# A change to a kernel

A Trainium2 kernel in raw Bass. Each change is traced through the code before it is run; then its result is given, and at the end why.

## The inputs

From the reference program:

~~~python
D_MODEL = 1024
BATCH = 1
SEQ = 1024
DEPTH = 2
DEC_BATCH = 8
DEC_SEQ = 1
PAST_LEN = 8192
PAGE_SIZE = 128
N_EVEN = (DEPTH + 1) // 2
N_ODD = DEPTH // 2
S5_WIDTH = D_MODEL // 2
S5_GROUP = 16
S5_GROUPS = S5_WIDTH // S5_GROUP
S5_STATE = 64
MLA_HEADS = 16
MLA_NOPE = 64
MLA_ROPE = 32
MLA_V = 64
MLA_Q_LORA = 384
MLA_KV_LORA = 256
MLA_THETA = 10000.0
MLA_SCALE = 1.0 / math.sqrt(MLA_NOPE + MLA_ROPE)
SWA_HEADS = 16
SWA_KV_HEADS = 4
SWA_HD = 64
SWA_GQ = SWA_HEADS // SWA_KV_HEADS
WINDOW = 128
ROT_DIM = SWA_HD // 4
ROPE_THETA = 500000.0
SWA_SCALE = 1.0 / math.sqrt(SWA_HD)
D_FF = 2816
CONV_W = 3
EPS = 1e-6
NEG = -1e30
Q_BLOCK = 128
EVEN_IN = S5_WIDTH + MLA_Q_LORA + MLA_KV_LORA + MLA_ROPE
EVEN_MIX = S5_WIDTH + MLA_HEADS * MLA_V
ODD_IN = (SWA_HEADS + 2 * SWA_KV_HEADS) * SWA_HD
ODD_MIX = SWA_HEADS * SWA_HD
kernel_name = 'hybrid_s5_mla_swa_convffn_step'
~~~

The reference program's inputs, by name, type and shape:

~~~text
x_prompt: float32 [1, 1024, 1024]
x_sample: float32 [8, 1, 1024]
page_table: int32 [8, 64]
state_s5_re: float32 [1, 8, 32, 64]
state_s5_im: float32 [1, 8, 32, 64]
cache_mla_ckv: float32 [1, 640, 128, 256]
cache_mla_krope: float32 [1, 640, 128, 32]
cache_swa_k: float32 [1, 8, 128, 4, 64]
cache_swa_v: float32 [1, 8, 128, 4, 64]
state_ffn_conv: float32 [2, 8, 2, 2816]
norm_mix: float32 [2, 1024]
norm_ffn: float32 [2, 1024]
final_norm: float32 [1024]
e_w_in: float32 [1, 1024, 1184]
e_s5_lam_re: float32 [1, 32, 64]
e_s5_lam_im: float32 [1, 32, 64]
e_s5_log_dt: float32 [1, 32]
e_s5_b_re: float32 [1, 32, 64, 16]
e_s5_b_im: float32 [1, 32, 64, 16]
e_s5_c_re: float32 [1, 32, 16, 64]
e_s5_c_im: float32 [1, 32, 16, 64]
e_s5_d: float32 [1, 512]
e_s5_w_glu: float32 [1, 512, 512]
e_s5_b_glu: float32 [1, 512]
e_q_norm: float32 [1, 384]
e_w_uq: float32 [1, 384, 16, 96]
e_kv_norm: float32 [1, 256]
e_w_uk: float32 [1, 256, 16, 64]
e_w_uv: float32 [1, 256, 16, 64]
e_w_out: float32 [1, 1536, 1024]
o_w_in: float32 [1, 1024, 1536]
o_sinks: float32 [1, 16]
o_w_out: float32 [1, 1024, 1024]
f_w_gate: float32 [2, 1024, 2816]
f_w_up: float32 [2, 1024, 2816]
f_conv_w: float32 [2, 3, 2816]
f_conv_b: float32 [2, 2816]
f_w_down: float32 [2, 2816, 1024]
~~~

## The kernel

This version passes the check below. Parts that the changes do not touch are left out, as marked.

~~~python
import math
from contextlib import ExitStack
import numpy as np
import concourse.bass as bass
from concourse import mybir
F32 = mybir.dt.float32
F32R = mybir.dt.float32r
I32 = mybir.dt.int32
ALU = mybir.AluOpType
ACT = mybir.ActivationFunctionType
AX = mybir.AxisListType.X
P = 128
D = 1024
KD = D // P
T = 1024
NS = 8
# ... lines 17 to 23 left out
PAGES = PAST // PAGE
# ... lines 25 to 27 left out
QL, KVL = 384, 256
H = 16
NOPE, ROPE, DV = 64, 32, 64
# ... lines 31 to 35 left out
MLA_SCALE = 1.0 / float(np.sqrt(NOPE + ROPE))
SWA_SCALE = 1.0 / float(np.sqrt(HD))
MAGIC = 12582912.0
class Chain:
    def __init__(self, eng, sem, start):
        self.eng, self.sem, self.n, self.local = eng, sem, start, 0
# ... lines 42 to 45 left out
    def settle(self):
        self.eng.wait_ge(self.sem, self.n)
    def link(self, ins):
        self.mark(ins)
        self.settle()
# ... lines 51 to 56 left out
class Slabs:
    def __init__(self, nc, sb, sem, ones):
        self.nc, self.ones = nc, ones
# ... lines 60 to 75 left out
    def split(self, pool, s, n, kc):
# ... lines 77 to 83 left out
        nc.gpsimd.tensor_tensor(self.lo[:, s, 0:kc, :], raw, hi.bitcast(F32),
                                ALU.subtract).then_inc(self.split_done[s], 1)
    def products(self, pe, s, n, kc, x_hi, x_lo, before=()):
# ... lines 87 to 99 left out
def build(nc, A, O):
    with ExitStack() as outer:
        def scope(ctx):
            def sb(name, shape, dt=F32):
                return ctx.enter_context(nc.sbuf_tensor("sb_" + name, shape, dt))
# ... lines 105 to 107 left out
        def sem(name):
            return outer.enter_context(nc.semaphore(name))
        osb, _ = scope(outer)
        const_in = sem("const_in")
        ones = osb("ones", [P, P])
        slabs = Slabs(nc, osb, sem, ones)
        ident = osb("ident", [P, P])
# ... lines 115 to 127 left out
        V = nc.vector
# ... lines 129 to 131 left out
        with nc.Block() as block:
            @block.sync
            def _(sp):
                sp.dma_start(ident[:, :], A["ident"]).then_inc(const_in, 16)
# ... lines 136 to 140 left out
            def _(dve):
                nc.vector.memset(ones[:, :], 1.0)
                nc.vector.memset(eps[:, :], EPS)
                for s in range(2):
                    dve.sem_inc(slabs.split_done[s], 1)
                    dve.sem_inc(slabs.mm_done[s], 1)
                    dve.sem_inc(slabs.free[s], 1)
# ... lines 148 to 159 left out
        def norm_dve(dve, i, m, x, gain, acc, sq):
            if gain is not None:
                dve.wait_ge(norm_hi, 8 * i + m + 1)
                V.scalar_tensor_tensor(out=lo(m), in0=x, scalar=gain, in1=hi(m).bitcast(F32),
                                       op0=ALU.mult, op1=ALU.subtract).then_inc(norm_lo, 1)
# ... lines 165 to 169 left out
        def norm_sums(pe, i, acc, dst, t):
# ... lines 171 to 173 left out
            nc.tensor.matmul(dst(t), ones[:, :], acc[:, t * TT:(t + 1) * TT], start=True, stop=True).then_inc(norm_sum, 1)
        def norm_roots(act, i, dst, width):
            for t in range(3):
                act.wait_ge(norm_sum, 3 * i + t + 1)
                nc.scalar.activation(rstd[:, t * TT:(t + 1) * TT], dst(t), ACT.Sqrt,
                                     scale=1.0 / width, bias=eps[:, 0:1]).then_inc(norm_root, 1)
# ... lines 180 to 209 left out
        with ExitStack() as ctx:
# ... lines 211 to 228 left out
            with nc.Block() as block:
                @block.sync
                def _(sp):
# ... lines 232 to 236 left out
                    for q in range(2, 10):
                        slabs.load(sp, q % 2, q // 2 + n0, KD, A["e_w_in"][tile(q)])
                        if q == 7:
                            sp.wait_ge(tab_done, 1)
                            sp.dma_start(kr_rot[:, :, :], A["rot_mla"][0:ROPE]).then_inc(kr_in, 16)
# ... lines 242 to 254 left out
                def _(pe):
                    def lat_sums(i, a, *ts):
                        pe.wait_ge(lat_added, (2, 3)[i])
                        for t in ts:
                            if t == 2:
                                pe.wait_ge(lat_root, 3 * i + 1)
                            nc.tensor.matmul(tot(t), ones[:, :], a[:, thirds[t]], start=True, stop=True).then_inc(lat_sum, 1)
# ... lines 262 to 273 left out
                def _(act):
                    ch = Chain(act, act_chain, chain_at["act"])
                    act.wait_ge(par_in, 16)
                    nc.scalar.activation(dtv, par[:, 2, :], ACT.Exp).then_inc(dt_done, 1)
                    act.wait_ge(th_done, 1)
                    nc.scalar.activation(mag, v1, ACT.Exp).then_inc(dt_done, 1)
# ... lines 280 to 289 left out
                    nc.scalar.copy(v3(z[:, tile(0), :]), slabs.out[:, 0, :, 0:TT]).then_inc(slabs.free[0], 1)
# ... lines 291 to 305 left out
                def _(dve):
# ... lines 307 to 352 left out
                    def scale(i, r, c0, cols, g0):
# ... lines 354 to 374 left out
                    dve.sem_inc(tab_done, 1)
# ... lines 376 to 426 left out
        sel = zsb("dec_sel", [P, H])
# ... lines 428 to 442 left out
        with ExitStack() as ctx:
# ... lines 444 to 467 left out
            with nc.Block() as block:
# ... lines 469 to 479 left out
                def _(pe):
                    MM = nc.tensor.matmul
# ... lines 482 to 571 left out
                def _(act):
                    ch = Chain(act, act_chain, chain_at["act"])
                    act.wait_ge(bt_done, 1)
                    for r in range(2):
                        nc.scalar.copy(bpow[:, 0, r, :, :].rearrange("p a b -> p (a b)"), bank[:, 4 + r, :]).then_inc(bt_ev, 1)
                    for m in range(4):
                        nc.scalar.copy(u4[:, m, :, :], z[:, m, 0:T].rearrange("p (c j) -> p j c", j=LC)).then_inc(u_ready, 1)
                    for l in range(1, LC):
                        b0 = (0, 6, 4, 6)[l]
                        act.wait_ge(wst_done, l)
                        for r in range(2):
                            nc.scalar.copy(wst[:, l - 1, r, :, :].rearrange("p a b -> p (a b)"), bank[:, b0 + r, :]).then_inc(wst_ev, 1)
# ... lines 584 to 594 left out
                def _(dve):
# ... lines 596 to 619 left out
                    over = lambda ap, n: ap.unsqueeze(1).broadcast_to((P, n, NTILE5, 32))
                    by32 = lambda ap, n: ap.unsqueeze(3).broadcast_to((P, n, NTILE5, 32))
# ... lines 622 to 628 left out
                    V.tensor_tensor(bpow[:, 1:LC, 0, :, :], ws(0, 3), ws(1, 3), ALU.subtract)
                    tt(bpow[:, 1:LC, 1, :, :], ws(2, 3), ws(3, 3), ALU.add)
                    dve.sem_inc(bpow_done, 3)
                    zb = [v.unsqueeze(2).broadcast_to((P, NTILE5, 32)) for v in (zr, zi)]
# ... lines 633 to 637 left out
                    V.tensor_tensor(czw[:, 0], t3(0), t3(1), ALU.subtract)
                    tt(t3(2), t3(2), t3(3), ALU.add)
                    ts(czw[:, 1], t3(2), -1.0, None, ALU.mult)
                    dve.sem_inc(cz_done, 1)
# ... lines 642 to 648 left out
                    V.tensor_tensor(ca[:, :, 1, :, :], ws(2, 4), ws(3, 4), ALU.subtract).then_inc(ca_done, 1)
                    dve.wait_ge(ca_done, 1)
                    def products_of_steps():
                        for l in range(LC):
                            dve.wait_ge(kt_done, l + 1)
                            m = V.tensor_tensor(kt[:, l], bank[:, 4 + l, :].rearrange("p (m c) -> p m c", m=4),
                                                blk[:, :].unsqueeze(1).broadcast_to((P, 4, P)), ALU.mult)
# ... lines 656 to 660 left out
                    for q in range(4):
# ... lines 662 to 679 left out
                        dve.sem_inc(s_read, 1)
                        ch.mark(V.tensor_tensor(w[2], w[2], w[3], ALU.subtract))
                        fourth = ch.n
                        for part, ready in ((0, third), (1, fourth)):
                            upto(ready)
                            for k in range(4):
                                m = V.tensor_tensor_scan(g[:, part, k, :], mag4[:, 4 * q + k:4 * q + k + 1].broadcast_to((P, NC5)),
# ... lines 687 to 697 left out
                        V.tensor_tensor(hh[:, q % 2, 0, :, 4:NC5 + 4], w[0], w[2], ALU.subtract)
                        upto(ch.n)
                        ch.link(V.tensor_tensor(hh[:, q % 2, 1, :, 4:NC5 + 4], w[1], w[3], ALU.add))
                        dve.sem_inc(h_done, 1)
# ... lines 702 to 705 left out
                    b8 = lambda v: v.unsqueeze(2).broadcast_to((P, NTILE5, NS))
                    for r, (zs, zo, a0, a1, op) in enumerate(((zr, zi, ar, ai, ALU.subtract), (zi, zr, ai, ar, ALU.add))):
# ... lines 708 to 715 left out
                    dve.sem_inc(hs_done, 1)
                    for r, (a0, a1, op) in enumerate(((zr, zi, ALU.subtract), (zi, zr, ALU.add))):
# ... lines 718 to 720 left out
                    dve.sem_inc(fin_done, 1)
# ... lines 722 to 757 left out
        HG, QK = 4, NOPE + ROPE
        with ExitStack() as ctx:
# ... lines 760 to 772 left out
            pv_done, o_done = sem("mla_pv"), sem("mla_o")
# ... lines 774 to 790 left out
            with nc.Block() as block:
                @block.sync
                def _(sp):
# ... lines 794 to 799 left out
                    sp.dma_start(sel[:, :], A["sel"]).then_inc(dec_w_in, 16)
                @block.gpsimd
                def _(pool):
                    with pool.Fori(0, 4) as gi:
                        for pr in range(NPAIR):
                            big = pr % 2
                            pool.wait_ge(rinv_done, gi * NPAIR + (pr + 1))
                            nc.gpsimd.tensor_tensor(diag[:, big], ident[:, :].unsqueeze(1).broadcast_to((P, 2, P)),
                                                    rinv[:, 2 * big:2 * big + 2].unsqueeze(2).broadcast_to((P, 2, P)),
                                                    ALU.mult).then_inc(diag_done, 1)
                @block.tensor
                def _(pe):
                    MM = nc.tensor.matmul
                    with pe.Fori(0, 4) as gi:
                        def queries(tile, b0):
                            for t in range(3):
                                for k in range(3):
                                    m = MM(bank[:, b0 + t, 0:TT], wq[:, k, tile * P:(tile + 1) * P],
                                           z[:, 4 + k, t * TT:(t + 1) * TT], start=k == 0, stop=k == 2)
                            m.then_inc(proj, 1)
                        def keys(tile, b0):
                            for t in range(2):
                                for k in range(2):
                                    m = MM(bank[:, b0 + t, :], wkv[:, k, tile * P:(tile + 1) * P],
# ... lines 824 to 836 left out
                        for v, b0 in enumerate((5, 6, 7, 0)):
                            if v == 1:
                                pe.wait_ge(dve_ev, gi * 5 + 3)
                            for half in range(2):
                                tok = slice((2 * v + half) * P, (2 * v + half + 1) * P)
                                for k in range(2):
                                    m = MM(bank[:, b0, half * 256:half * 256 + 256], z[:, 7 + k, tok],
                                           wkv[:, k, 2 * P:4 * P], start=k == 0, stop=k == 1)
                            m.then_inc(proj, 1)
                        def scores(u):
# ... lines 847 to 851 left out
                            for c0 in range(0, (qb + 1) * P, 512):
                                c1 = min((qb + 1) * P, c0 + 512)
                                m = MM(score(u)[:, c0:c1], qg[:, h, qb * P:(qb + 1) * P], kg[:, h, c0:c1], start=True, stop=True)
                            m.then_inc(s_done, 1)
                        def turn(u):
                            qd, big, hh, qb, h = unit(u)
                            pe.wait_ge(exp_done, gi * UNITS + (u + 2))
                            for b, b0, nb in batches(u):
                                if b >= 2:
                                    pe.wait_ge(t_ev, gi * NB + b)
                                for q in range(nb):
                                    m = nc.tensor.transpose(bank[:, 5 + b % 2, q * P:(q + 1) * P],
                                                            prob[big][:, hh, (b0 + q) * P:(b0 + q + 1) * P], ident[:, :])
                                m.then_inc(t_done, 1)
                        def values(pr):
# ... lines 867 to 870 left out
                            for kb in range(qb + 1):
                                for hh in range(2):
                                    MM(bank[hh * DV:(hh + 1) * DV, 7, big * 256:big * 256 + P],
# ... lines 874 to 876 left out
                            for hh in range(2):
                                m = MM(bank[hh * DV:(hh + 1) * DV, 7, big * 256 + P:big * 256 + 2 * P], ones[:, 0:DV],
                                       diag[:, big, hh, :], start=True, stop=True)
                            m.then_inc(pv_done, 1)
# ... lines 881 to 893 left out
                def _(act):
                    act.sem_inc(exp_done, 1)
                    act.sem_inc(t_ev, 1)
                    with act.Fori(0, 4) as gi:
                        act.wait_ge(proj, gi * NPROJ + 1)
                        nc.scalar.copy(split3(qraw[:, :]), bank[:, 0:3, 0:TT]).then_inc(act_ev, 1)
                        act.wait_ge(proj, gi * NPROJ + 2)
                        for hh in range(2):
                            m = nc.scalar.copy(split3(qg[0:NOPE, hh, :]), bank[hh * NOPE:(hh + 1) * NOPE, 3:6, 0:TT])
                        m.then_inc(act_ev, 1)
                        act.wait_ge(proj, gi * NPROJ + 5)
                        for hh in range(2):
                            m = nc.scalar.copy(split2(kg[0:NOPE, 2 + hh, :]), bank[hh * NOPE:(hh + 1) * NOPE, 3:5, :])
                        m.then_inc(act_ev, 1)
                        for v, b0 in ((1, 6), (3, 0)):
                            act.wait_ge(proj, gi * NPROJ + (6 + v))
                            nc.scalar.copy(vg[:, 2 * v:2 * v + 2, :], split2(bank[:, b0, :])).then_inc(act_ev, 1)
                        def exponential(u):
# ... lines 912 to 915 left out
                            nc.scalar.activation(prob[big][:, hh, 0:(qb + 1) * P], score(u), ACT.Exp, scale=MLA_SCALE,
                                                 bias=nmx[:, u % 4:u % 4 + 1],
                                                 accum_out=rs[:, qd % 2, 2 * big + hh:2 * big + hh + 1]).then_inc(exp_done, 1)
                        def turned(u):
                            qd, big, hh, qb, _ = unit(u)
                            if qd >= 2:
                                act.wait_ge(pv_done, gi * NPAIR + (2 * (qd - 2) + big + 1))
                            for b, b0, nb in batches(u):
                                act.wait_ge(t_done, gi * NB + (b + 1))
                                nc.scalar.copy(probT[big][:, qd % 2, hh, b0:b0 + nb, :],
# ... lines 926 to 932 left out
                def _(dve):
                    ch = Chain(dve, dve_chain, chain_at["dve"])
                    dve.sem_inc(o_done, 1)
                    V.tensor_copy(kg[NOPE:QK, :, :], z[0:ROPE, 9, 0:T].unsqueeze(1).broadcast_to((ROPE, HG, T)))
# ... lines 937 to 940 left out
                    with dve.Fori(0, 4) as gi:
# ... lines 942 to 961 left out
                        def maximum(u):
# ... lines 963 to 967 left out
                            ch.link(V.tensor_reduce(mx[:, c], s, AX, ALU.max))
                            V.tensor_scalar(nmx[:, c], mx[:, c], -MLA_SCALE, None, ALU.mult).then_inc(mx_done, 1)
                        def inverse(pr):
                            big = pr % 2
                            dve.wait_ge(exp_done, gi * UNITS + (last_of(pr) + 2))
                            V.reciprocal(rinv[:, 2 * big:2 * big + 2],
                                         rs[:, pr // 2 % 2, 2 * big:2 * big + 2]).then_inc(rinv_done, 1)
                        def outputs(pr):
                            qd, big, _, qb, _ = unit(last_of(pr))
                            dve.wait_ge(pv_done, gi * NPAIR + (pr + 1))
# ... lines 978 to 995 left out
        UP, GP, HP = 16, 4, 32
        NU, CKS, CW = PAGES // UP, 3, KVL + ROPE
        NJ = CW // 32
        WU = NS * NU
        with ExitStack() as ctx:
            sb, ps = scope(ctx)
            page_row = sb("dec_page_row", [1, NS * PAGES], I32)
            ql, qr4 = sb("dec_ql", [P, 2, NS, H]), sb("dec_qr4", [P, NS, H])
            qall, qc = sb("dec_qall", [P, NS, KVL // 32, H]), sb("dec_qc", [P, 2, NJ, HP])
            cn = sb("dec_cn", [P, 2, NS, H])
            ck = sb("dec_ck", [P, CKS, UP, CW])
            ckT = sb("dec_ckT", [P, 2, UP, CW])
            flat = lambda c0, c1: z[:, c0:c1, :].rearrange("p a t -> p (a t)")
            prob = flat(0, 2)[:, 0:2 * UP * 32].rearrange("p (x t) -> p x t", x=2)
            probT = flat(2, 4)[:, 0:2 * UP * 32].rearrange("p (x t) -> p x t", x=2)
            o_all = flat(4, 6)[:, 0:NS * KVL].rearrange("p (n c) -> p n c", n=NS)
# ... lines 1012 to 1025 stand in the diff
                    page_row[0:1, w * UP + g * GP + pages[0]:w * UP + g * GP + pages[-1] + 1], engines=[kind], min_val=0,
                    max_val=POOL_PAGES - 1, skip_runtime_bounds_check_because="page numbers name pages of the pool")
                for q, page in zip(pages, numbers):
                    eng.dma_start(ck[:, w % CKS, g * GP + q, :], A["cache"][bass.ds(page, 1)].rearrange("a s c -> s (a c)")
                                  ).then_inc(page_in[(w % CKS) * 4 + g], 16)
            sp_pages, act_pages = (0, 1), (2, 3)
            def fetch_sp(sp, w):
                if w >= CKS:
                    sp.wait_ge(pv_done, w - CKS + 1)
                for g in range(4):
                    fetch(sp, mybir.EngineType.SP, w, g, sp_pages)
            def fetch_act(act, w):
                if w >= CKS:
                    act.wait_ge(pv_done, w - CKS + 1)
                for g in range(4):
                    fetch(act, mybir.EngineType.Activation, w, g, act_pages)
            with nc.Block() as block:
# ... lines 1043 to 1049 left out
                def _(pe):
                    MM = nc.tensor.matmul
                    pe.wait_ge(dec_w_in, 48)
                    for h in range(H):
                        for c in range(2):
                            m = MM(bank[:, 6, (c * H + h) * NS:(c * H + h + 1) * NS], wukT[:, h, c * P:(c + 1) * P],
                                   qs[0:NOPE, h, :], start=True, stop=True)
                    m.then_inc(pe_i, 1)
# ... lines 1058 to 1071 stand in the diff
                        pe.wait_ge(turned, 2 * w + half + 1)
                        if w >= 2 and half == 0:
                            pe.wait_ge(p_done, w - 1)
                        x, pages = w % 2, slice(half * UP // 2, (half + 1) * UP // 2)
                        for j in range(NJ):
                            for b in range(4):
                                m = MM(bank[quads[b], x, half * 256:half * 256 + 256], qc[quads[b], (w // NU) % 2, j, :],
                                       ckT[quads[b], x, pages, 32 * j:32 * j + 32], start=j == 0, stop=j == NJ - 1)
                        if half:
                            m.then_inc(s_done, 1)
# ... lines 1082 to 1087 stand in the diff
                            for g in range(4):
                                p = 4 * q + g
                                m = MM(bank[quads[g], 2 + x, 0:KVL], probT[:, x, 32 * p:32 * p + 32],
                                       ck[:, w % CKS, p, 0:KVL], start=q == 0, stop=q == GP - 1)
                        m.then_inc(pv_done, 1)
# ... lines 1093 to 1113 stand in the diff
                                   wuv[:, c, h * DV:(h + 1) * DV], olat[:, c, :, h], start=c == 0, stop=c == 1)
                    m.then_inc(pe_i, 1)
                by_block = lambda ap: ap.rearrange("p n (a j) h -> p a n j h", a=2)
                @block.scalar
                def _(act):
                    act.wait_ge(pages_in, 16)
                    for w in range(CKS):
                        fetch_act(act, w)
                    act.wait_ge(dve_i, 1)
                    for b in range(2, 4):
                        for j in range(4):
                            m = nc.scalar.copy(by_block(qall[quads[b]])[:, :, :, j, :], ql[quads[j]])
                    m.then_inc(q_copied, 1)
                    act.wait_ge(dve_i, 2)
                    for w in range(WU):
                        x, k = w % 2, slice(w % 2, w % 2 + 1)
                        act.wait_ge(mx_done, w + 1)
                        if w >= 2:
                            act.wait_ge(pt_done, w - 1)
                            act.wait_ge(o_ev, w - 1)
# ... lines 1134 to 1143 stand in the diff
                    for j in range(4):
                        V.tensor_copy(qr4[32 * j:32 * j + 32, :, :], qs[NOPE:QK, :, :].rearrange("p h n -> p n h"))
                    for c in range(2):
                        V.tensor_copy(cn[:, c], z[:, 7 + c, T:NT].unsqueeze(2).broadcast_to((P, NS, H)))
                    V.memset(qc[:, :, :, :], 0.0)
                    V.memset(m_all[:, :], NEG)
                    V.memset(l_all[:, :], 0.0)
                    V.memset(o_all[:, :, :], 0.0)
# ... lines 1152 to 1157 left out
                                m.then_inc(turned, 1)
                    turn(0, (0, 1))
                    dve.wait_ge(pe_i, 1)
                    ch.link(V.tensor_copy(ql[:, :, :, :], bank[:, 6, 0:2 * H * NS].rearrange("p (c h n) -> p c n h", c=2, h=H)))
                    dve.sem_inc(dve_i, 1)
                    for b in range(2):
                        for j in range(4):
# ... lines 1165 to 1178 stand in the diff
                    def maximum(w):
                        n, k = w // NU, slice(w % 2, w % 2 + 1)
                        old = m_all[:, n:n + 1]
                        dve.wait_ge(s_done, w + 1)
                        ch.link(V.tensor_reduce(cmax[:, 0:1], bank[:, w % 2, :], AX, ALU.max))
                        for b in range(1, 4):
                            V.tensor_copy(cmax[0:32, b:b + 1], cmax[quads[b], 0:1])
                        ch.link(V.tensor_copy(cmax[0:32, 4:5], m_all[0:32, n:n + 1]))
                        ch.link(V.tensor_reduce(mnew[0:32, :], cmax[0:32, :], AX, ALU.max))
                        for b in range(1, 4):
                            m = V.tensor_copy(mnew[quads[b], :], mnew[0:32, :])
                        ch.link(m)
                        V.tensor_tensor(drop[:, k], old, mnew[:, :], ALU.subtract)
                        V.tensor_scalar(nbias[:, k], mnew[:, :], -MLA_SCALE, None, ALU.mult).then_inc(mx_done, 1)
                        dve.wait_ge(mx_done, w + 1)
                        V.tensor_tensor(old, mnew[:, :], mnew[:, :], ALU.max)
                    def turn_prob(w):
                        dve.wait_ge(p_done, w + 1)
                        V.transpose(probT[:, w % 2, :], prob[:, w % 2, :]).then_inc(pt_done, 1)
                    def outputs(w):
                        n, k = w // NU, slice(w % 2, w % 2 + 1)
                        dve.wait_ge(pv_done, w + 1)
                        if w:
                            dve.wait_ge(o_ev, w)
                        V.scalar_tensor_tensor(out=l_all[:, n:n + 1], in0=l_all[:, n:n + 1], scalar=decay[:, k],
# ... lines 1204 to 1210 stand in the diff
                        if w + 1 < WU:
                            turn(w + 1, (0, 1))
                        if w:
                            outputs(w - 1)
                        maximum(w)
                        if w + 1 < WU:
                            turn(w + 1, (2,))
                        turn_prob(w)
# ... lines 1219 to 1248 stand in the diff
        ffn_small_in, ffn_c_done, ffn_act_done, ffn_a_done, ffn_ahi_done, ffn_alo_done = (
            sem("ffn_" + n) for n in ("small_in", "conv", "gelu", "a", "a_hi", "a_lo"))
        GROUPS = (6, 6, 5, 5)
        FFN_PAIRS = KF + 4 * len(GROUPS)
        a_hi, a_lo = at("ffn_a_hi", 16, [P, 6, NT], F32R), at("ffn_a_lo", 22, [P, 6, NT], F32R)
        g, c, u, a = (at("ffn_" + n, 28 + q, [P, NT + (2 if q == 0 else 0)], skip=32 if q else 0) for q, n in enumerate("gcua"))
# ... lines 1255 to 1302 left out
        def ffn_act(act, layer, n):
            k0 = layer * KF
            for gs in GROUPS:
                with act.Fori(0, gs) as ci:
# ... lines 1307 to 1312 left out
                    nc.scalar.copy(a_hi[:, bass.ds(ci, 1), :], a[:, :]).then_inc(ffn_ahi_done, 1)
                n, k0 = n + gs + KD // 2, k0 + gs
        def ffn_dve(dve, ch, layer, n, x, last):
            if layer == 0:
                dve.sem_inc(ffn_alo_done, 1)
# ... lines 1318 to 1321 left out
            for grp, gs in enumerate(GROUPS):
                base_n, k0 = ch.n, layer * KF + c0
                with dve.Fori(0, gs) as ci:
# ... lines 1325 to 1330 left out
                    dve.sem_inc(slabs.free[0], 1)
# ... lines 1332 to 1342 left out
                    dve.sem_inc(ffn_c_done, 1)
                    dve.wait_ge(slabs.mm_done[1], ci + (n + 2))
                    ch.link(V.tensor_tensor(v3(u[:, :]), v3(rstd), slabs.out[:, 1, :, 0:TT], ALU.mult))
                    dve.sem_inc(slabs.free[1], 1)
                    dve.wait_ge(ffn_act_done, ci + (k0 + 1))
                    ch.link(V.tensor_tensor(a[:, :], a[:, :], u[:, :], ALU.mult))
                    dve.sem_inc(ffn_a_done, 1)
                    dve.wait_ge(ffn_ahi_done, ci + (k0 + 1))
                    ch.link(V.tensor_tensor(a_lo[:, bass.ds(ci, 1), :], a[:, :],
                                            a_hi[:, bass.ds(ci, 1), :].bitcast(F32), ALU.subtract))
                    dve.sem_inc(ffn_alo_done, 1)
# ... lines 1354 to 1397 left out
        def out_parts(act, src, p, n):
# ... lines 1399 to 1401 left out
            for k in range(4):
                nc.scalar.copy((mA_hi, mB_hi)[p % 2][:, k, :], src(k)).then_inc(part_hi, 1)
        def out_rests(dve, src, p, p0):
            for k in range(4):
                dve.wait_ge(part_hi, p0 + 4 * p + k + 1)
                V.tensor_tensor((mA_lo, mB_lo)[p % 2][:, k, :], src(k), (mA_hi, mB_hi)[p % 2][:, k, :].bitcast(F32),
                                ALU.subtract).then_inc(part_lo, 1)
# ... lines 1409 to 1425 left out
        with ExitStack() as ctx:
# ... lines 1427 to 1433 left out
            with nc.Block() as block:
# ... lines 1435 to 1455 left out
                def _(pe):
# ... lines 1457 to 1461 left out
                    for q in range(12):
                        slabs.products(pe, q % 2, n_in + q // 2, KD, hi, lo, hooks[q] if q < 2 else ())
                        if q in (6, 8):
                            for v in ((0, 1), (2, 3))[q // 8]:
# ... lines 1466 to 1471 left out
                                for w in range(4):
                                    m = nc.tensor.transpose(extra[:, v % 2, w * P:(w + 1) * P],
                                                            z1[:, 10 + w % 2, (2 * v + w // 2) * P:(2 * v + w // 2 + 1) * P],
                                                            ident[:, :])
                                m.then_inc(vt_done, 1)
                @block.scalar
                def _(act):
# ... lines 1479 to 1488 left out
                    for v in range(4):
                        act.wait_ge(vt_done, v + 1)
                        nc.scalar.copy(vn[:, 2 * v:2 * v + 2, :].rearrange("p a b -> p (a b)"), extra[:, v % 2, :]).then_inc(vt_ev, 1)
                @block.vector
                def _(dve):
# ... lines 1494 to 1510 left out
                    for q in range(12):
# ... lines 1512 to 1515 left out
                        dve.sem_inc(slabs.free[q % 2], 1)
# ... lines 1517 to 1524 left out
        with ExitStack() as ctx:
            sb, ps = scope(ctx)
            sb("swa_fence", [P, 28 * NT])
            sinks = sb("sinks", [P, H])
# ... lines 1529 to 1548 left out
            pv_done, o_ev = sem("swa_pv_done"), sem("swa_o_ev")
            units = [(s, p, half) for s in range(2) for p in range(2) for half in range(2)]
# ... lines 1551 to 1556 left out
            with nc.Block() as block:
                @block.sync
                def _(sp):
# ... lines 1560 to 1571 left out
                    with sp.Fori(0, 3) as i:
                        for s in range(2):
                            sp.wait_ge(pv_done, i * UN + (4 * s + 6))
# ... lines 1575 to 1579 left out
                def _(pe):
                    MM = nc.tensor.matmul
                    pe.sem_inc(t_done, 4)
                    pe.sem_inc(pv_done, 2)
                    pe.wait_ge(mask_done, 1)
                    def scores(i, j):
                        s, p, half = units[j]
                        if p == 0 and half == 0:
                            pe.wait_ge(stage_in[s], i * 48 + 48)
                        pe.wait_ge(exp_done, i * UN + (j + 1))
                        mk = mask0_r[:, bass.ds(i, 1), :] if s == 0 else mask_r[:, :].unsqueeze(1)
                        b = [bank[:, 2 * (j % 2) + par, :] for par in range(2)]
                        for par in range(2):
                            MM(b[par].rearrange("p (a k) -> p a k", a=2), ident_r[:, :], mk.broadcast_to((P, 2, 2 * P)),
                               start=True, stop=False)
                        for a in range(2):
                            for par, rows in enumerate(par_rows):
                                m = MM(b[par][:, a * 2 * P:(a + 1) * 2 * P], q_s[rows, s, 4 * p + 2 * half + a, :],
                                       k_s[rows, s, p, :], start=False, stop=a == 1)
                        m.then_inc(s_done, 1)
                    def turn(i, j):
                        pe.wait_ge(prob_done, i * UN + (j + 1))
                        for kb in range(2):
                            pe.wait_ge([ta_ev, td_ev][kb], i * UN + (j + 1))
                            for a in range(4):
                                m = nc.tensor.transpose(bank[:, 4 + kb, a * P:(a + 1) * P],
                                                        prob[:, j % 2, a, kb * P:(kb + 1) * P], ident[:, :])
                            m.then_inc(t_done, 1)
                    def values(i, j):
                        s, p, half = units[j]
                        pe.wait_ge(ta_ev, i * UN + (j + 2))
                        pe.wait_ge(td_ev, i * UN + (j + 2))
                        pe.wait_ge(o_ev, i * UN + (j + 1))
                        for kb in range(2):
                            for par, rows in enumerate(par_rows):
                                d0 = p * P + par * HD
                                m = MM(bank[rows, 6 + j % 2, 0:2 * P], v_s[:, s, kb, d0:d0 + HD],
                                       probT[:, j % 2, kb, par * 2 * P:(par + 1) * 2 * P], start=kb == 0, stop=kb == 1)
                        m.then_inc(pv_done, 1)
# ... lines 1619 to 1635 left out
                def _(act):
                    act.sem_inc(exp_done, 2)
                    act.sem_inc(ta_ev, 1)
                    act.sem_inc(o_ev, 2)
                    def exponential(i, j):
                        act.wait_ge(mx_done, i * UN + (j + 1))
                        act.wait_ge(t_done, i * 2 * UN + (2 * j + 2))
                        for a in range(4):
                            nc.scalar.activation(prob[:, j % 2, a, :], bank[:, 2 * (j % 2) + a // 2, (a % 2) * 2 * P:(a % 2 + 1) * 2 * P],
                                                 ACT.Exp, scale=SWA_SCALE, bias=nm[:, j % 2, a:a + 1],
                                                 accum_out=rs[:, j % 2, a:a + 1])
                        nc.scalar.activation(es[:, j % 2, :], dsm[:, j % 2, :], ACT.Exp).then_inc(exp_done, 1)
                    def turned(i, j):
                        act.wait_ge(t_done, i * 2 * UN + (2 * j + 5))
                        act.wait_ge(pv_done, i * UN + (j + 1))
                        nc.scalar.copy(probT[:, j % 2, 0, :], bank[:, 4, :]).then_inc(ta_ev, 1)
                    def outputs(i, j):
                        s, p, half = units[j]
                        c0 = 4 * p + 2 * half
                        act.wait_ge(pv_done, i * UN + (j + 3))
                        nc.scalar.copy(mix1[:, c0:c0 + 2, bass.ds(i * 2 * P + s * P, P)],
                                       bank[:, 6 + j % 2, 0:2 * P].rearrange("p (a q) -> p a q", a=2)).then_inc(o_ev, 1)
# ... lines 1658 to 1672 left out
                def _(dve):
                    V = nc.vector
                    ch = Chain(dve, dve_chain, chain_at["dve"])
                    dve.sem_inc(td_ev, 1)
# ... lines 1677 to 1682 left out
                    def maximum(i, j):
                        s, p, half = units[j]
# ... lines 1685 to 1693 left out
                        V.tensor_tensor(heads(dsm), sink, heads(m4), ALU.subtract).then_inc(mx_done, 1)
# ... lines 1695 to 1702 left out
                    def turned(i, j):
                        dve.wait_ge(t_done, i * 2 * UN + (2 * j + 6))
                        dve.wait_ge(pv_done, i * UN + (j + 1))
# ... lines 1706 to 1729 left out
            NH = NS * H
            s_sb, snew, m_all, pn, es1, rin = (sb("dec1_" + n, [P, NH]) for n in ("s", "snew", "m", "pn", "es", "rin"))
# ... lines 1732 to 1736 left out
            with nc.Block() as block:
# ... lines 1738 to 1741 left out
                def _(pe):
                    MM = nc.tensor.matmul
# ... lines 1744 to 1757 left out
                    nc.tensor.transpose(bank[:, 2, 0:P], s_sb[:, :], ident[:, :]).then_inc(pe1, 1)
                    pe.wait_ge(dv1, 3)
                    MM(bank[:, 3, 0:P], ones[:, :], dg[:, :], start=True, stop=True).then_inc(pe1, 1)
                    pe.wait_ge(ac1, 1)
                    MM(bank[:, 4, 0:P], ones[:, :], s_sb[:, :], start=True, stop=True).then_inc(pe1, 1)
# ... lines 1763 to 1779 left out
                def _(dve):
# ... lines 1781 to 1796 left out
                    nh = lambda ap: ap.rearrange("p (n h) -> p n h", h=H)
# ... lines 1798 to 1800 left out
                    V.tensor_scalar(dg[:, :], ident[:, :], cm[:, 0:1], None, ALU.mult).then_inc(dv1, 1)
# ... lines 1802 to 1807 left out
                    V.tensor_tensor(nh(es1[:, :]), sink, nh(m_all[:, :]), ALU.subtract).then_inc(dv1, 1)
# ... lines 1809 to 1826 left out
        with ExitStack() as ctx:
# ... lines 1828 to 1834 left out
            with nc.Block() as block:
# ... lines 1836 to 1850 left out
                def _(pe):
# ... lines 1852 to 1856 left out
                    for t in range(3):
                        pe.wait_ge(norm_added, 7 * 4 + 7)
                        nc.tensor.matmul(end(t), ones[:, :], acc[:, thirds[t]], start=True, stop=True).then_inc(norm_sum, 1)
# ... lines 1860 to 1895 left out
def _rotary(width, rows, theta, positions, rotated=None):
    half = width // 2
# ... lines 1898 to 1903 left out
def _layout(I):
# ... lines 1905 to 1947 left out
    A["sel"] = np.tile(np.eye(2 * H, H, dtype=f), (4, 1))
# ... lines 1949 to 1992 left out
~~~

## The check

Each version is built for the chip and then run in the instruction-level simulator with its race detector on. The run must end, and the outputs must be finite and agree with the reference within bounds. A version can fail by a data race, a semaphore race, a deadlock, NaN or inf, wrong values, a read of memory that it has not written, or a refusal by the build. The simulator fills memory that was never written with NaN and refuses most reads of bytes that still belong to an earlier tile. The race detector takes semaphore waits and drains, with what follows from them, as order. Queue order serves between TensorE's matmuls and transposes, except in the row-tile case below; on another engine it does not order a compute instruction's write after an earlier compute instruction's read, whatever the distance. It also counts as data races, when nothing orders them, two engines on one PSUM bank and 32-partition quadrant, reads included; two matmuls from different row tiles of one tiling mode into one bank and quadrant; and two Pool instructions in which different Q7 cores both read or both write the same 16 partitions, the cores being counted from each operand's start partition. A wait on an engine's compute instruction covers its earlier compute instructions. Most reads of SBUF or PSUM bytes last written under another tensor's name are refused, padding included.

## Change 1, to the kernel above

~~~diff
--- before.py
+++ after.py
@@ -1012,14 +1012,13 @@
             m_all, l_all = sb("dec_m", [P, NS]), sb("dec_l", [P, NS])
             cmax, mnew = sb("dec_cmax", [P, 5]), sb("dec_mnew", [P, 1])
             nbias, drop, decay, rs = (sb("dec_" + n, [P, 2]) for n in ("nbias", "drop", "decay", "rs"))
-            top8, top, wts = sb("dec_top8", [NS, HP]), sb("dec_top", [NS, 4, HP]), sb("dec_w", [P, NS])
             lsel, rtot, olat = sb("dec_lsel", [P, NS, H]), sb("dec_rtot", [P, NS, H]), sb("dec_olat", [P, 2, NS, H])
             bank = ps("dec_bank", [P, 8, 512])
             page_in = [sem(f"dec_page_in{q}") for q in range(CKS * 4)]
-            pe_i, dve_i, act_i = sem("dec_pe_i"), sem("dec_dve_i"), sem("dec_act_i")
+            pe_i, dve_i = sem("dec_pe_i"), sem("dec_dve_i")
             q_ready, q_copied, turned, mx_done = sem("dec_q_ready"), sem("dec_q_copied"), sem("dec_turned"), sem("dec_mx")
             s_done, p_done, pt_done = sem("dec_s"), sem("dec_p"), sem("dec_pt")
-            pv_done, o_ev = sem("dec_pv"), sem("dec_o_ev")
+            pv_done, o_ev, own_done, own_ev = sem("dec_pv"), sem("dec_o_ev"), sem("dec_own"), sem("dec_own_ev")
             quads = [slice(32 * b, 32 * b + 32) for b in range(4)]
             def fetch(eng, kind, w, g, pages):
                 _, numbers = nc.values_load_multi_w_load_instructions(
@@ -1058,14 +1057,23 @@
                     pe.wait_ge(dve_i, 1)
                     for n in range(NS):
                         for half in range(2):
-                            MM(bank[0:H, n // 2, (n % 2) * KVL + half * P:(n % 2) * KVL + (half + 1) * P],
-                               cn[:, half, n, :], ident[:, :], start=True, stop=True)
-                            MM(bank[0:H, 7, n:n + 1], ql[:, half, n, :], z[:, 7 + half, T + n:T + n + 1],
+                            MM(bank[0:H, 3, n:n + 1], ql[:, half, n, :], z[:, 7 + half, T + n:T + n + 1],
                                start=half == 0, stop=False)
-                        m = MM(bank[0:H, 7, n:n + 1], qr4[0:ROPE, n, :], z[0:ROPE, 9, T + n:T + n + 1],
+                        m = MM(bank[0:H, 3, n:n + 1], qr4[0:ROPE, n, :], z[0:ROPE, 9, T + n:T + n + 1],
                                start=False, stop=True)
                     m.then_inc(pe_i, 1)
-                    pe.wait_ge(dve_i, 2)
+                    def own_values():
+                        for n in range(NS):
+                            for half in range(2):
+                                m = MM(bank[0:H, 4 + n // 2, (n % 2) * KVL + half * P:(n % 2) * KVL + (half + 1) * P],
+                                       cn[:, half, n, :], ident[:, :], start=True, stop=True)
+                        m.then_inc(own_done, 1)
+                    def blocks(n):
+                        pe.wait_ge(o_ev, NU * (n + 1))
+                        for half in range(2):
+                            m = MM(bank[:, 6, (half * NS + n) * H:(half * NS + n + 1) * H],
+                                   o_all[:, n, half * P:(half + 1) * P], sel[:, :], start=True, stop=True)
+                        return m
                     def scores(w, half):
                         if w % NU == 0 and half == 0:
                             pe.wait_ge(q_ready, w // NU + 1)
@@ -1082,6 +1090,8 @@
                     def values(w):
                         x = w % 2
                         pe.wait_ge(pt_done, w + 1)
+                        if w == 0:
+                            pe.wait_ge(own_ev, 1)
                         if w >= 2:
                             pe.wait_ge(o_ev, w - 1)
                         for q in range(GP):
@@ -1093,21 +1103,18 @@
                     scores(0, 0)
                     for w in range(WU):
                         scores(w, 1)
+                        if w == 0:
+                            own_values()
                         if w + 1 < WU:
                             scores(w + 1, 0)
                         values(w)
+                        if w % NU == 1 and w > NU:
+                            blocks(w // NU - 1)
+                    blocks(NS - 1)
                     pe.wait_ge(dve_i, 3)
-                    nc.tensor.transpose(bank[0:NS, 7, 0:P], m_all[:, :], ident[:, :]).then_inc(pe_i, 1)
+                    MM(bank[:, 7, 0:NS * H], ones[:, :], lsel.rearrange("p n h -> p (n h)"), start=True, stop=True
+                       ).then_inc(pe_i, 1)
                     pe.wait_ge(dve_i, 4)
-                    nc.tensor.transpose(bank[:, 5, 0:NS], top.rearrange("p a h -> p (a h)"), ident[0:NS, 0:NS]).then_inc(pe_i, 1)
-                    pe.wait_ge(dve_i, 5)
-                    MM(bank[:, 4, 0:NS * H], ones[:, :], lsel.rearrange("p n h -> p (n h)"), start=True, stop=True)
-                    for n in range(NS):
-                        for half in range(2):
-                            m = MM(bank[:, 0, (half * NS + n) * H:(half * NS + n + 1) * H],
-                                   o_all[:, n, half * P:(half + 1) * P], sel[:, :], start=True, stop=True)
-                    m.then_inc(pe_i, 1)
-                    pe.wait_ge(dve_i, 6)
                     for h in range(H):
                         for c in range(2):
                             m = MM(bank[(h % 2) * DV:(h % 2 + 1) * DV, 1, (h // 2) * NS:(h // 2 + 1) * NS],
@@ -1134,10 +1141,12 @@
                         nc.scalar.activation(prob[:, x, :], bank[:, x, :], ACT.Exp, scale=MLA_SCALE, bias=nbias[:, k],
                                              accum_out=rs[:, k])
                         nc.scalar.activation(decay[:, k], drop[:, k], ACT.Exp, scale=MLA_SCALE).then_inc(p_done, 1)
+                        if w == 0:
+                            act.wait_ge(own_done, 1)
+                            nc.scalar.copy(o_all[0:H, :, :].rearrange("p (a b) c -> p a (b c)", b=2), bank[0:H, 4:8, :]
+                                           ).then_inc(own_ev, 1)
                         if w >= 1 and w + CKS - 1 < WU:
                             fetch_act(act, w + CKS - 1)
-                    act.wait_ge(act_i, 1)
-                    nc.scalar.activation(wts[:, :], wts[:, :], ACT.Exp, scale=MLA_SCALE).then_inc(act_i, 1)
                 @block.vector
                 def _(dve):
                     ch = Chain(dve, dve_chain, chain_at["dve"])
@@ -1165,14 +1174,6 @@
                             m = V.tensor_copy(by_block(qall[quads[b]])[:, :, :, j, :], ql[quads[j]])
                     ch.mark(m)
                     turn(0, (2, 3))
-                    dve.wait_ge(pe_i, 2)
-                    ch.link(V.tensor_copy(m_all[0:H, :], bank[0:H, 7, 0:NS]))
-                    for b in range(1, 4):
-                        V.tensor_copy(m_all[quads[b], :], m_all[0:32, :])
-                    V.memset(l_all[0:H, :], 1.0)
-                    ch.link(V.tensor_copy(o_all[0:H, :, :].rearrange("p (a b) c -> p a (b c)", b=2), bank[0:H, 0:4, :]))
-                    dve.sem_inc(dve_i, 1)
-                    dve.wait_ge(q_copied, 1)
                     def queries(n):
                         V.tensor_copy(qc[:, n % 2, 0:NJ - 1, 0:H], qall[:, n, :, :])
                         V.tensor_copy(qc[:, n % 2, NJ - 1, 0:H], qr4[:, n, :]).then_inc(q_ready, 1)
@@ -1204,7 +1205,14 @@
                                                in1=rs[:, k], op0=ALU.mult, op1=ALU.add)
                         V.scalar_tensor_tensor(out=o_all[:, n, :], in0=o_all[:, n, :], scalar=decay[:, k],
                                                in1=bank[:, 2 + w % 2, 0:KVL], op0=ALU.mult, op1=ALU.add).then_inc(o_ev, 1)
+                    dve.wait_ge(q_copied, 1)
                     queries(0)
+                    dve.wait_ge(pe_i, 2)
+                    ch.link(V.tensor_copy(m_all[0:H, :], bank[0:H, 3, 0:NS]))
+                    for b in range(1, 4):
+                        V.tensor_copy(m_all[quads[b], :], m_all[0:32, :])
+                    ch.link(V.memset(l_all[0:H, :], 1.0))
+                    dve.sem_inc(dve_i, 1)
                     for w in range(WU):
                         if (w + 1) % NU == 0 and w + 1 < WU:
                             queries((w + 1) // NU)
@@ -1219,30 +1227,18 @@
                         if w + 1 < WU:
                             turn(w + 1, (3,))
                     outputs(WU - 1)
-                    ch.link(V.tensor_copy(cmax[:, 0:1], mnew[:, :]))
                     dve.wait_ge(o_ev, WU)
+                    ch.link(V.tensor_tensor(lsel[:, :, :], l_all[:, :].unsqueeze(2).broadcast_to((P, NS, H)),
+                                            sel[:, :].unsqueeze(1).broadcast_to((P, NS, H)), ALU.mult))
                     dve.sem_inc(dve_i, 1)
                     dve.wait_ge(pe_i, 3)
-                    ch.link(V.tensor_reduce(top8[:, :], bank[0:NS, 7, 0:P].rearrange("p (a h) -> p h a", a=4), AX, ALU.max))
-                    ch.link(V.tensor_copy(top[:, :, :], top8[:, :].unsqueeze(1).broadcast_to((NS, 4, HP))))
+                    nh = lambda ap: ap.rearrange("p (n h) -> p n h", h=H)
+                    ch.link(V.reciprocal(rtot[:, :, :], nh(bank[:, 7, 0:NS * H])))
+                    for c in range(2):
+                        m = V.tensor_tensor(olat[:, c], nh(bank[:, 6, c * NS * H:(c + 1) * NS * H]), rtot[:, :, :], ALU.mult)
+                    ch.link(m)
                     dve.sem_inc(dve_i, 1)
                     dve.wait_ge(pe_i, 4)
-                    V.tensor_tensor(wts[:, :], m_all[:, :], bank[:, 5, 0:NS], ALU.subtract).then_inc(act_i, 1)
-                    dve.wait_ge(act_i, 2)
-                    ch.link(V.tensor_tensor(l_all[:, :], l_all[:, :], wts[:, :], ALU.mult))
-                    V.tensor_tensor(lsel[:, :, :], l_all[:, :].unsqueeze(2).broadcast_to((P, NS, H)),
-                                    sel[:, :].unsqueeze(1).broadcast_to((P, NS, H)), ALU.mult)
-                    ch.link(V.tensor_tensor(o_all[:, :, :], o_all[:, :, :], wts[:, :].unsqueeze(2).broadcast_to((P, NS, KVL)),
-                                            ALU.mult))
-                    dve.sem_inc(dve_i, 1)
-                    dve.wait_ge(pe_i, 5)
-                    nh = lambda ap: ap.rearrange("p (n h) -> p n h", h=H)
-                    ch.link(V.reciprocal(rtot[:, :, :], nh(bank[:, 4, 0:NS * H])))
-                    for c in range(2):
-                        m = V.tensor_tensor(olat[:, c], nh(bank[:, 0, c * NS * H:(c + 1) * NS * H]), rtot[:, :, :], ALU.mult)
-                    ch.link(m)
-                    dve.sem_inc(dve_i, 1)
-                    dve.wait_ge(pe_i, 6)
                     V.tensor_copy(mixa[:, :, T:NT], bank[:, 1, 0:8 * NS].rearrange("p (a n) -> p a n", n=NS))
                     chain_at["dve"] = ch.n
         mid.close()
~~~

### Trace

1. Hunks in order.
 - Declarations: drops `top8`, `top`, `wts` and `act_i`; adds `own_done`, `own_ev`.
 - PE prologue: own scores move from bank 7 to bank 3. The own value transposes leave banks 0–3 for banks 4–7 in `own_values()`. New `blocks(n)` writes bank 6. `pe.wait_ge(dve_i, 2)` goes.
 - `values`: at w == 0, waits `own_ev` 1.
 - PE main loop: calls `own_values()` and `blocks`. The tail loses the transposes of `m_all` and `top`; the `lsel` product moves to bank 7.
 - ACT: copies banks 4–7 into `o_all[0:H]` at w == 0; the final Exp on `wts` goes.
 - DVE prologue: the `m_all`/`l_all`/`o_all` seed block leaves its place after `turn(0, (2, 3))`. `q_copied` and `queries(0)` now precede a shorter seed block.
 - DVE tail: weights removed; `lsel`, `rtot`, `olat` are taken directly.

2. Algebra of the dropped weights. `maximum` reduces the four quadrants and the old maximum into `mnew[0:32]`, then copies to `mnew[quads[b], :]`. The seed goes to every quadrant by `V.tensor_copy(m_all[quads[b], :], m_all[0:32, :])`. All four quadrants of a head therefore hold one maximum, and the removed weight was exp(0) = 1. `lsel` with `sel` (four tiled 32×16 identities) sums the quadrants, and rows 16–31 are multiplied by zero with finite values. The numbers survive.

3. Counts. PAGES is 8192/128 = 64, NU = 4, WU = 32. `w % NU == 1 and w > NU` gives w = 5, 9, …, 29, hence `blocks(0)` to `blocks(6)`, then `blocks(7)`. `blocks(0)` waits `o_ev` 4, which `values(5)` already required (w − 1 = 4). `blocks(6)` at w = 29 waits 28, again the value of `values(29)`. `blocks(7)` waits 32, posted by `outputs(31)` after `pv_done` 32. No cycle appears.

4. `dve_i`: 1 after `ql`, 2 after the seed, 3 after `lsel`, 4 after `olat`. PE waits 1, 3, 4; ACT waits 1, 2. `pe_i`: 1 `ql`, 2 own scores, 3 `lsel` product, 4 final product; DVE waits the same four. Each wait has its one increment, and `own_done`/`own_ev` each have one.

5. Is bank 3 shared unsafely? The DVE reads it after `pe_i` 2. PE next writes it in `values(1)`, behind `pt_done` 2, which the DVE posts after the linked seed block. Within the own scores the groups for n run one after another, so a later start clears only finished bits. Closed by `pt_done`.

6. Banks 4–7. The DVE's bank 6 read of `ql` is settled before `dve_i` 1, which PE waits for before anything else here. `own_values` writes, ACT waits `own_done`, and `values(0)` waits `own_ev`; `blocks` and the bank 7 product come later on PE. `olat` reads bank 6 after `pe_i` 3, which covers `blocks(7)`. Each block output is a single matmul with start, so clearing bits keeps earlier columns. The ACT copy reads 4 × 512 fp32 from PSUM, within the Trainium skill's 4K free limit on the ScalarE page.

7. Does ACT's write of `o_all[0:H]` race with the DVE? The memset precedes the link before `dve_i` 1, on which `own_values` depends. The first update, `outputs(0)`, waits `pv_done` 1, which follows `own_ev`. Ordered both ways. The later `blocks(n)` read follows the last write of row n.

8. Hang at w = 0: scores(0,1) gives `s_done` 1, `maximum(0)` gives `mx_done` 1, ACT proceeds to `p_done` and `own_ev`. PE has queued `own_values` before `scores(1, 0)`, which needs only `turned` 3. It drains. ACT's entry wait `dve_i` 2 needs only `pe_i` 2. No hang.

9. Losing PE's `dve_i` 2: it guarded DVE reads of banks 0–3. Now only bank 3 is read there (step 5). `scores(0, 0)` still waits `q_ready` and `turned`.

10. Moved DVE read. The prologue writes `m = V.tensor_copy(by_block(qall[quads[b]])...)` for b in 0, 1, then `ch.mark(m)`, then `turn(0, (2, 3))`. Formerly the next items were `ch.link(V.tensor_copy(m_all[0:H, :], ...))` and a second link, whose settle covers the earlier marked copies, and only then `queries(0)`. Now `dve.wait_ge(q_copied, 1)` and `queries(0)` come straight after `turn`, and `V.tensor_copy(qc[:, n % 2, 0:NJ - 1, 0:H], qall[:, n, :, :])` reads all 128 partitions of `qall`. Which wait orders partitions 0–63?

11. Candidates. `q_copied` is posted by ACT for its own quadrants 2 and 3; ACT had waited only `dve_i` 1, which precedes the DVE copies. `ch.mark`, unlike `link`, does not settle: `link` is mark plus settle. `pe_i` 2 and both links of the seed block now follow the read. `turn`'s printed line only increments `turned`; its other lines are left out, and nothing printed there waits on the chain. The `qr4` and `qc` memset inputs are covered by the link before `dve_i` 1; `qall` is not.

12. Could distance suffice? The Trainium skill's VectorE page says the drain does not make a same-engine read-after-write safe, though one intervening op removed the stale read in measurement. Transposes do intervene, so silicon values would probably be right. The detector, however, takes semaphore waits and drains as order, and queue order only on TensorE. The passing code follows this too: `upto(ready)` is placed before the scans of part 1 although four scans separate them from the marked write. The pair on `qall` is left unordered.

13. Remaining tail: `dve.wait_ge(o_ev, WU)` settles `l_all` before `lsel`; reciprocal and `olat` have one PSUM input each; links separate `rtot` from `olat`. Nothing further. The forecast ranks the `qall` read in `queries(0)` first: it is met on every schedule before the first score. The doubt is whether the detector credits the intervening transposes or an unseen wait in `turn`. A data race is expected.

Verdict before the run: it fails with a data race (chance of passing: 36 in 100).

### Result

The version failed with a data race.

~~~text
RaceCondition: Single-core race (core 0)
READ(sb_dec_qall) without proper synchronization with prior op WRITE(sb_dec_qall) which is DVE instruction #952, but this READ is only synchronized with DVE instructions through #951.
Prior Instruction I-11418 : DVE TensorCopy out=[dt.float32@sb_dec_qall_set:[[1024, 32], [64, 2], [128, 8], [1, 16]]] in=[dt.float32@sb_dec_ql_set:[[256, 32], [1, 256]]] 
Current Instruction I-11431 : DVE TensorCopy wait:S[dec_q_copied]>=1 out=[dt.float32@sb_dec_qc_set:[[576, 128], [32, 8], [1, 16]]] in=[dt.float32@sb_dec_qall_set:[[1024, 128], [1, 128]]] 
~~~

## Trying a fix

Steps 10 and 11 found it: DVE write #952 is a copy into `qall`; the full-width read in `queries(0)`, gated by `dec_q_copied` alone, is synchronized only through #951. A repair needs the chain wait between `ch.mark(m)` and that read, placed after `turn` so the transposes stay unheld.

~~~diff
--- before.py
+++ after.py
@@ -1207,4 +1207,5 @@
                                                in1=bank[:, 2 + w % 2, 0:KVL], op0=ALU.mult, op1=ALU.add).then_inc(o_ev, 1)
                     dve.wait_ge(q_copied, 1)
+                    ch.settle()
                     queries(0)
                     dve.wait_ge(pe_i, 2)
~~~

`ch.settle()` waits for the count that `ch.mark(m)` posts on the last of the eight copies, which covers the earlier ones; `q_copied` covers the ACT half. The wait adds no increment and needs only DVE work already issued, so neither a changed count nor a deadlock follows. The remaining risk is a race later in the changed phase, hidden so far, around `o_all`, bank 3 or bank 6; their printed waits appear complete. Chance of passing: 90 in 100.

The patched version passed the check.

The pass confirms that the one added `ch.settle()` orders the copies into `qall` before `queries(0)` reads them, and the check found no second fault; the patched version was not run on a chip. The patch cures the fault. What `ch.mark(m)` counts rests on left-out lines. It gives up only the freedom to start `queries(0)` before those copies complete, and keeps the change whole.

## Why change 1 failed

A completion wait or a drain has to order a VectorE write before a later read of the same bytes on the same engine; the check's order rule grants queue order only between TensorE instructions. Before the change, the first `ch.link` of the seed block, ahead of `queries(0)`, supplied that wait.

Chip: unclear. The Trainium skill's VectorE page says DRAIN does not make a same-engine read-after-write safe, but that one intervening DVE op removed the measured stale read; `turn`'s transposes likely intervene.

The trace in hindsight. The forecast was right. Steps 10 and 11 decided it, and step 12 applied the order rule that the message bears out.

The result settles both doubts of step 13: `turn` held no covering wait, and intervening ops earned no credit. Until the run, that point leaned on `turn`'s left-out lines. The trace named no second fault, and the patched version's pass showed none. The counts of steps 3 and 4 hold on recount: `blocks` at w = 5 to 29 with waits 4 to 28, then 32, and the `dve_i` and `pe_i` sequences. Step 8 is wrong that ACT's wait for `dve_i` 2 needs only `pe_i` 2: after the change the DVE also waits for `q_copied` before it posts that count. ACT posts `q_copied` before its own wait, so there is still no hang.

To carry over. When a block is moved or delayed on VectorE, list the `ch.link` or `settle` calls that went with it, and check that every earlier access they covered still has a wait or a drain before the next conflicting access on the same engine.
